# A change to a kernel

A Trainium2 kernel in raw Bass. Each change is traced through the code before it is run; then its result is given, and at the end why.

## The inputs

From the reference program:

~~~python
D_MODEL = 1024
BATCH = 1
SEQ = 256
DEPTH = 1
DEC_BATCH = 1
DEC_SEQ = 1024
PAST_LEN = 256
GRID_W = 64
N_HEADS = 8
HEAD_DIM = 64
V_DIM = 2 * HEAD_DIM
ATTN_WIDTH = N_HEADS * V_DIM
D_HYENA = D_MODEL // 2
HYENA_ORDER = 2
FILTER_EMB = 33
FILTER_HIDDEN = 64
D_FF = 4 * D_MODEL
ROPE_THETA = 10000.0
EPS = 1e-6
Q_BLOCK = 128
DECAY_TARGET = 1e-2
FAST_DECAY_PCT = 0.3
SLOW_DECAY_PCT = 1.5
Q_COLS = N_HEADS * 2 * HEAD_DIM
K_COLS = N_HEADS * 2 * HEAD_DIM
V_COLS = N_HEADS * V_DIM
HY_COLS = 3 * D_HYENA
GATE_COLS = 2 * D_MODEL
IN_COLS = Q_COLS + K_COLS + V_COLS + HY_COLS + GATE_COLS
SPLITS = (Q_COLS, Q_COLS + K_COLS, Q_COLS + K_COLS + V_COLS, Q_COLS + K_COLS + V_COLS + HY_COLS)
kernel_name = "diff_hyena_prefix_dit_step"
~~~

The reference program's inputs, by name, type and shape:

~~~text
x_prompt: float32 [1, 256, 1024]
x_sample: float32 [1, 1024, 1024]
cache_k: float32 [1, 1, 256, 8, 2, 64]
cache_v: float32 [1, 1, 256, 8, 128]
c: float32 [1, 1024]
c_ctx: float32 [1024]
w_ada: float32 [1, 1024, 6144]
b_ada: float32 [1, 6144]
norm1_g: float32 [1, 1024]
norm2_g: float32 [1, 1024]
w_in: float32 [1, 1024, 6656]
lam_q1: float32 [1, 64]
lam_k1: float32 [1, 64]
lam_q2: float32 [1, 64]
lam_k2: float32 [1, 64]
attn_subln_g: float32 [1, 128]
conv_w: float32 [1, 3, 1536]
conv_b: float32 [1, 1536]
filt_w1: float32 [1, 33, 64]
filt_b1: float32 [1, 64]
filt_w2: float32 [1, 64, 64]
filt_b2: float32 [1, 64]
filt_w3: float32 [1, 64, 2048]
filt_freq: float32 [1, 64]
hy_bias: float32 [1, 2, 512]
w_br_attn: float32 [1, 1024, 1024]
w_br_hy: float32 [1, 512, 1024]
w_out: float32 [1, 1024, 1024]
w_up: float32 [1, 1024, 4096]
w_down: float32 [1, 4096, 1024]
final_g: float32 [1024]
~~~

## The kernel

This version passes the check below. Parts that the changes do not touch are left out, as marked.

~~~python
from contextlib import ExitStack, contextmanager
import math
import numpy as np
import concourse.bass as bass
from concourse import mybir
F32 = mybir.dt.float32
F32R = mybir.dt.float32r
ALU = mybir.AluOpType
ACT = mybir.ActivationFunctionType
AX = mybir.AxisListType
P = 128
D = 1024
KD = D // P
CTX, LAT, PAST = 256, 1024, 256
T = CTX + LAT
TT = T // P
SEGS = [(0, CTX), (CTX, LAT)]
CHUNKS = [(0, 256), (256, 512), (768, 512)]
NC = len(CHUNKS)
# ... lines 20 to 23 left out
FF = 4 * D
# ... lines 25 to 27 left out
Q_U, K_U, U_U, G_U = 8, 8, 12, 16
# ... lines 29 to 59 left out
def products(pe, out, w_hi, w_lo, x_hi, x_lo, first, last, loose=False):
# ... lines 61 to 64 left out
    at, m = CHUNKS[c]
# ... lines 66 to 76 left out
def stage_heads(nc, g, h_hi, h_lo, ahead_at, ahead_hi, ahead_lo):
# ... lines 78 to 85 left out
    with stage(nc, "hd") as st:
# ... lines 87 to 129 left out
        def _(sp):
            def load(j):
                if j >= AHEAD + 2:
                    sp.wait_ge(lo_done, j - 1 - AHEAD)
                src = g.d["w_proj"][j // 2 + j % 2 * Q_U] if j < N_QK else g.d["w_v"][j - N_QK]
                sp.dma_start(raw[j % 2][:], src).then_inc(raw_in[j % 2], 16)
# ... lines 136 to 153 left out
            for n in range(N_QK):
# ... lines 155 to 159 left out
                sp.wait_ge(evac, (n + 1) * NC)
# ... lines 161 to 197 left out
        def _(act):
            def weights(j):
                act.wait_ge(raw_in[j % 2], 16 * ((j - AHEAD) // 2 + 1))
                if QUARTERS <= j < N_QK + QUARTERS:
                    act.wait_ge(out_mm, NC * (j - QUARTERS + 1))
                elif j == N_QK + NB * QUARTERS - 1:
                    act.wait_ge(out_mm, QK_O + TT)
                elif j >= N_QK + QUARTERS:
                    act.wait_ge(quarter, j - N_QK - QUARTERS + 1)
                act.activation(w_hi[j % QUARTERS][:], raw[j % 2][:], ACT.Copy).then_inc(hi_done, 1)
# ... lines 208 to 217 left out
            for n in range(N_QK):
# ... lines 219 to 224 left out
                for c, (at, m) in enumerate(CHUNKS):
                    to = at + PAST if n % 2 and c else at
                    act.wait_ge(out_mm, n * NC + c + 1)
# ... lines 228 to 238 left out
        def _(pool):
            def weights(j):
                pool.wait_ge(hi_done, j + 1 - AHEAD)
                pool.tensor_tensor(w_lo[j % QUARTERS][:], raw[j % 2][:], w_hi[j % QUARTERS][:], ALU.subtract
                                   ).then_inc(lo_done, 1)
# ... lines 244 to 353 left out
def stage_attention(nc, g, h_hi, h_lo, w_hi, w_lo, l0_all, ss_all):
# ... lines 355 to 367 left out
    with stage(nc, "at") as st:
# ... lines 369 to 376 left out
        st.sb("first", [P, 4 * KD * P])
# ... lines 378 to 403 left out
        def _(sp):
            def load(j):
                if j >= AHEAD + 2:
                    sp.wait_ge(lo_done, j - 1 - AHEAD)
                sp.dma_start(raw[j % 2][:], g.d["w_proj"][N_QK + j]).then_inc(raw_in[j % 2], 16)
# ... lines 409 to 419 left out
            for u in range(STEPS):
# ... lines 421 to 424 left out
                if n is not None and n >= U_U:
                    sp.wait_ge(evac, NC * (n + 1))
# ... lines 427 to 450 left out
        def _(pool):
# ... lines 452 to 458 left out
            def weights(j):
                pool.wait_ge(hi_done, j + 1 - AHEAD)
                pool.tensor_tensor(w_lo[j % 2][:], raw[j % 2][:], w_hi[j % 2][:], ALU.subtract).then_inc(lo_done, 1)
# ... lines 462 to 471 left out
        def _(pe):
            def projection():
                for n in range(N):
                    if n >= AHEAD:
                        pe.wait_ge(lo_done, n + 1 - AHEAD)
                    for c, (at, m) in enumerate(THIRDS):
                        if n or c:
                            pe.wait_ge(evac, n * NC + c)
# ... lines 480 to 545 left out
        def _(act):
            def weights(j):
                act.wait_ge(raw_in[j % 2], 16 * ((j - AHEAD) // 2 + 1))
                if j >= 2:
                    act.wait_ge(out_mm, NC * (j - 1))
                act.activation(w_hi[j % 2][:], raw[j % 2][:], ACT.Copy).then_inc(hi_done, 1)
            def evacuate(x):
# ... lines 553 to 561 left out
                parts = [(0, m, 0 if n >= U_U else 2)] if c or n >= U_U else [(0, CTX, 1), (CTX, m - CTX, 2)]
# ... lines 563 to 566 left out
            def weigh_middle(n):
# ... lines 568 to 571 left out
                act.wait_ge(evac, NC * (n + 1))
# ... lines 573 to 678 left out
LAT_FT, CTX_FT = LAT // P, CTX // P
FTILES = LAT_FT + CTX_FT
HALF_T = [LAT // 2 // P, CTX // 2 // P]
# ... lines 682 to 697 left out
def filter_units():
    ctx = [(LAT_FT + j, c) for j in range(CTX_FT) for c in range(2)]
    low = [j for j in range(LAT_FT) if j % 2 == 0 and j < LAT_FT // 2 or LAT_FT // 2 <= j < 3 * LAT_FT // 4]
# ... lines 701 to 717 left out
def stage_head(nc, g, h_hi, h_lo, h_at):
# ... lines 719 to 722 left out
    RUN_AT = [x for x, (_, part) in enumerate(RUNS_OF) if part != "even"] + [R]
# ... lines 724 to 738 left out
    with stage(nc, "fd") as st:
        x_at = st.place()
        x_hi, x_lo = (st.sb(f"x{n}", [P, NL, CH], F32R) for n in ("hi", "lo"))
        xc_hi, xc_lo = (st.sb(f"xc{n}", [P, NX, CH], F32R) for n in ("hi", "lo"))
# ... lines 743 to 749 left out
        at = h_at
# ... lines 751 to 771 left out
        at = x_at + 4 * NL * CH
# ... lines 773 to 965 left out
        def _(pool):
# ... lines 967 to 974 left out
            def lower(i, low):
                src, x = SPLITS[i]
                pool.wait_ge(split_hi, i + 1)
                pool.tensor_tensor(lo_of(x), src, hi_of(x), ALU.subtract).then_inc(low, 1)
# ... lines 979 to 1016 left out
        def _(pe):
# ... lines 1018 to 1061 left out
            def unit(m):
# ... lines 1063 to 1075 left out
                parts = [ops] if RUN_AT[u + 1] - RUN_AT[u] == 1 else [ops[2:], ops[:2]]
# ... lines 1077 to 1151 left out
        def _(act):
# ... lines 1153 to 1173 left out
            def first_split(p):
                act.wait_ge(made, PAIR_ORDER.index((0, p)) + 1)
                for i in range(FIRST_AT[p], FIRST_AT[p + 1]):
                    upper(i)
            def square(k):
                act.wait_ge(*x_landed(k))
                act.activation(stream[k % STREAM][:], stream[k % STREAM][:], ACT.Square).then_inc(squared, 1)
# ... lines 1181 to 1188 left out
            def odd_split(p):
                act.wait_ge(made, PAIR_ORDER.index((1, p)) + 1)
# ... lines 1191 to 1193 left out
            def shift(k):
# ... lines 1195 to 1203 left out
                act.wait_ge(shifted, POOL_LOWS.index(k) + 1)
# ... lines 1205 to 1259 left out
            act.wait_ge(made, PAIR_ORDER.index((1, 0)) + 1)
# ... lines 1261 to 1476 left out
def stored_columns(mirror, tile):
    first, L, tile = (CTX, LAT, tile) if tile < HALF_T[0] else (0, CTX, tile - HALF_T[0])
    first += mirror * (L // 2)
    return slice(first + tile * P, first + (tile + 1) * P)
def folded_columns(mirror, tile):
    if not mirror:
        return stored_columns(mirror, tile)
    first, L, tile = (CTX, LAT, tile) if tile < HALF_T[0] else (0, CTX, tile - HALF_T[0])
# ... lines 1485 to 1504 left out
def stage_hyena(nc, g, z, v_at):
    JOBS = [(mirror, tile) for tile in range(HT) for mirror in range(2)]
    LAT_JOBS = 2 * HALF_T[0]
    with stage(nc, "hy") as st:
# ... lines 1509 to 1521 left out
        x1 = [st.over(f"x1{c}", spec_at + c * 4 * T, [P, T]) for c in range(2)] + [
# ... lines 1523 to 1540 left out
        def _(sp):
# ... lines 1542 to 1550 left out
            for c in range(2, CHT):
                sp.dma_start(x1[c][:], g.convT[CHT + c]).then_inc(x1_in, 16)
# ... lines 1553 to 1556 left out
            for c in range(2):
                sp.dma_start(x1[c][:], g.convT[CHT + c]).then_inc(x1_in, 16)
# ... lines 1559 to 1567 left out
        def _(pe):
# ... lines 1569 to 1600 left out
            def forward(o, j, c, tiles, last):
                hi, lo = (e_hi, e_lo) if even_tile(j) == (c == 0) else (o_hi, o_lo)
                unit, at = (2 * j + c, 0) if j < LAT_FT else (FWD_U - 1, 2 * (j - LAT_FT) + c - HALF_T[0])
                m = o * NU + unit
                first = 0 if j < LAT_FT else HALF_T[0]
# ... lines 1606 to 1614 left out
            for o in range(2):
# ... lines 1616 to 1634 left out
                for i in range(HT):
# ... lines 1636 to 1642 left out
                    for x, (q, half) in enumerate(PARTS):
                        hi, lo = (gs_hi, gs_lo) if half else (gc_hi, gc_lo)
# ... lines 1645 to 1818 left out
def stage_merge(nc, g, z, z_at, l0_all, ss_all, early_at, x2, o_first):
# ... lines 1820 to 1829 left out
    with stage(nc, "mg") as st:
# ... lines 1831 to 1833 left out
        st.sb("early", [P, CHT * T + ON_Z * UNITS * VD])
# ... lines 1835 to 1874 left out
        def _(sp):
# ... lines 1876 to 1892 left out
            for n in range(KD):
# ... lines 1894 to 1897 left out
                if n + 2 < KD:
                    sp.wait_ge(summed, NC * (n + 1))
                    load_gates(n + 2, s)
            sp.wait_ge(mm, NC * (KD - 1))
            sp.dma_start(next_raw[:], g.d["w_tail"][0]).then_inc(next_in, 16)
        @block.scalar
        def _(act):
            def weights(n):
                s = n % 2
                act.wait_ge(raw_in[s], 16 * (n // 2 + 1))
                if n >= 2:
                    act.wait_ge(mm, NC * (n - 1))
                act.activation(w_hi[s][:], raw[s][:], ACT.Copy).then_inc(hi_done, 1)
# ... lines 1911 to 1954 left out
        def _(pool):
            def weights(n):
                pool.wait_ge(hi_done, n + 1)
                pool.tensor_tensor(w_lo[n % 2][:], raw[n % 2][:], w_hi[n % 2][:], ALU.subtract).then_inc(lo_done, 1)
            weights(0)
            weights(1)
            for n in range(KD):
                for c, (at, m) in enumerate(CHUNKS):
                    pool.wait_ge(gated, n * NC + c + 1)
# ... lines 1964 to 1966 left out
                    elif c == 0 and n == KD - 1:
                        pool.wait_ge(summed, NC * n)
# ... lines 1969 to 1976 left out
            pool.wait_ge(summed, NC * KD)
        @block.tensor
        def _(pe):
# ... lines 1980 to 2024 left out
            for n in range(1, KD):
                pe.wait_ge(lo_done, n + 1)
                for c in range(NC):
                    pe.wait_ge(gated, (n - 1) * NC + c + 1)
# ... lines 2029 to 2032 left out
        def _(dve):
# ... lines 2034 to 2075 left out
            for n in range(KD):
                dve.wait_ge(sig, n + 1)
                for c, (at, m) in enumerate(CHUNKS):
                    dve.wait_ge(mm, n * NC + c + 1)
# ... lines 2080 to 2089 left out
PARTS_OF = [(0, 2), (1, 3)]
OUT_BANKS = 5
GEMM_BANKS = 4
W_SLOTS = 4
GT = 4
GROUPS = FF // P // GT
PAIRS_UP = FF // P // 2
HK = KD // 2
def out_jobs():
    jobs = [(n, n, c) for n in range(KD) for c in (0, 1)]
    jobs += [(KD + n, n, 2) for n in range(KD)]
    jobs += [(2 * KD + n, n, 3) for n in range(KD)]
    return jobs
def up_products():
    begun = [(0, i, g) for i in (1, 2) for g in range(2)]
    first = [(0, i, 0) for i in (5, 6, 3, 7, 4)]
    early = [(1, 1, 0), (1, 2, 0)]
    second = [(0, i, 1) for i in (5, 6, 3, 7, 4)]
# ... lines 2108 to 2114 stand in the diff
    for i in range(GROUPS):
        last = i == GROUPS - 1
        if last:
            jobs += [(GT * i + n // 2, n, c) for c in C_ORDER for n in range(KD)]
        else:
            jobs += [(GT * i + n // 2, n, c) for n in range(KD) for c in range(NC)]
    return jobs
def stage_tail(nc, g, from_at, m_row, rows_to, next_at, next_raw, next_hi, next_lo):
    OUTS, DOWNS = out_jobs(), down_jobs()
    UPS, EMPTIED = up_products()
    N_OUT = 3 * KD
    N_DOWN = GT * GROUPS
    LAST_OUT = {j: x for x, (j, _, _) in enumerate(OUTS)}
    LAST_DOWN = {j: x for x, (j, _, _) in enumerate(DOWNS)}
    FIRST_LAST = len(DOWNS) - NC * KD
    UP_AT = {job: x for x, job in enumerate(UPS)}
    COPIED = {job: n + 1 for n, job in enumerate(x for x in EMPTIED if x[1] in (1, 5, 6))}
    RECTIFIED = {job: n + 1 for n, job in enumerate(x for x in EMPTIED if x[1] == 4)}
    MIXED = {job: n + 1 for n, job in enumerate(x for x in EMPTIED if x[1] in (2, 3, 7))}
    GROUP_AT = {1: (0, 0), 2: (0, 1), 5: (1, 0), 6: (1, 1), 3: (2, 0), 7: (2, 1), 4: (3, 0)}
    M_LATE = [4, 5, 0, 1, 2, 3, 6, 7]
    SQ0, SQ1 = KD, 3 * KD
    with stage(nc, "tl") as st:
# ... lines 2138 to 2147 left out
        x1 = st.over("x1", x_at, [P, KD, T])
        xr = st.over("xr", x_at, [P, KD, T], F32R)
        block_at = [first_at, first_at + KD * 8 * QUADS[0][1], second_at, second_at + KD * 8 * QUADS[2][1]]
        m_hi, m_lo = ([st.over(f"m{x}{c}", block_at[c] + i * 4 * KD * QUADS[c][1], [P, KD, QUADS[c][1]], F32R)
                       for c in range(NQ)] for i, x in enumerate(("hi", "lo")))
        def factor(name, at, w):
            return [st.over(f"{name}{x}", at + i * 4 * HK * w, [P, HK, w], dt)[:]
                    for i, x, dt in ((0, "hi", F32R), (1, "lo", F32R), (1, "whole", F32))]
        f = {}
        t_at = base
        for p, (c, d) in enumerate(PARTS_OF):
            w = QUADS[c][1]
            size = 8 * HK * w
            f["b11", p], f["b21", p] = (factor(f"{n}{p}", block_at[c] + i * size, w) for i, n in enumerate(("b11", "b21")))
            f["b22", p], f["t1", p] = (factor(f"{n}{p}", block_at[d] + i * size, w) for i, n in enumerate(("b22", "t1")))
            f["t2", p], f["t3", p] = (factor(f"{n}{p}", t_at + i * size, w) for i, n in enumerate(("t2", "t3")))
            t_at += 2 * size
            f["t4", p] = [x[:, HK:KD, QUADS[q][0]:QUADS[q][0] + w] for x, q in ((xr, d), (xr, c), (x1, c))]
        FACTOR = {1: "b11", 2: "b21", 5: "t1", 6: "t2", 3: "b22", 7: "t3", 4: "t4"}
        late_at = base + 2 * 8 * HK * QUADS[0][1]
# ... lines 2168 to 2173 left out
        slot_at = [w_at + slot * (1 + s) for s in range(W_SLOTS)]
        w_hi, w_lo = ([st.over(f"w{x}{s}", slot_at[s] + i * 4 * KD * P, [P, KD, P], F32R) for s in range(W_SLOTS)]
                      for i, x in enumerate(("hi", "lo")))
        w_hi1, w_lo1 = (st.over(f"w{x}one", base + 25600 + i * 4 * KD * P, [P, KD, P], F32R)
                        for i, x in enumerate(("hi", "lo")))
        sums_w = st.over("sumsw", slot_at[0], [P, 4, HK, P])
        g_hi, g_lo = ([st.over(f"g{x}{s}", slot_at[s + 1] + i * 4 * KD * P, [P, 2, HK, P], F32R) for s in range(3)]
                      for i, x in enumerate(("hi", "lo")))
        g_hi.append(st.over("ghi3", g3_at, [P, 1, HK, P], F32R))
        g_lo.append(st.over("glo3", g3_at + 4 * HK * P, [P, 1, HK, P], F32R))
        tmp = x1[:, 0:2]
# ... lines 2185 to 2204 left out
        spread, xm_done, shifted, first_h, first_l, t_made, late_h, a_done = (st.sem(x) for x in (
            "spread", "xm_done", "shifted", "first_h", "first_l", "t_made", "late_h", "a_done"))
        x1_out = [st.sem(f"x1_out{s}") for s in range(3)]
        low = {n: st.sem(f"low_{n}") for n in ("b22", "t1", "t2", "t3", "t4")}
# ... lines 2209 to 2212 left out
        u_in = [[st.sem(f"u_in{s}{k}") for k in range(GT)] for s in range(2)]
# ... lines 2214 to 2216 left out
        def quad(c):
            at, m = QUADS[c]
            return slice(at, at + m)
# ... lines 2220 to 2226 left out
        def source(j):
            if j < N_OUT:
                return j % KD
            if j < N_OUT + 2 * PAIRS_UP:
                u = j - N_OUT
                return KD + 2 * GT * (u // GT) + u % GT
            u = j - N_OUT - 2 * PAIRS_UP
            return KD + 2 * GT * (u // GT) + GT + u % GT
        def landed(j):
            return raw_in[j % 2], 16 * (j // 2 + j % 2)
        def up_cols(job):
            _, i, p = job
            return quad(PARTS_OF[p][i in (3, 7)])
        def sum_cols(q):
            if q < SQ0:
                return q, slice(0, MID)
            return q % KD, quad(1 + q // KD)
        def adds_before_sum(q):
            if q < SQ0:
# ... lines 2246 to 2248 left out
        def _(sp):
            def load(j):
                if 3 <= j <= N_OUT + 1:
                    sp.wait_ge(lo_done, j - 2)
                elif N_OUT + 1 < j <= N_OUT + 2 * PAIRS_UP + 1:
                    q = (j - N_OUT) // 2 - 1
                    sp.wait_ge(sums_made, 4 * q + 4)
                    sp.wait_ge(gl_done, 4 * q + (4 if j % 2 else 1))
                elif j > N_OUT + 2 * PAIRS_UP + 1:
                    sp.wait_ge(lo_done, j - 2 - 2 * PAIRS_UP)
                sp.dma_start(raw[j % 2][:], g.d["w_tail"][source(j)]).then_inc(raw_in[j % 2], 16)
            def keep(n, cols, sem):
                sp.dma_start(g.x1[n, :, cols], x1[:, n, cols]).then_inc(sem, 16)
            def store_u(job):
# ... lines 2263 to 2267 left out
                cols = quad(p)
# ... lines 2269 to 2271 left out
            def load_u(group):
# ... lines 2273 to 2276 left out
                for k in range(GT):
                    u = GT * group + k
# ... lines 2279 to 2281 left out
            def load_rows(rows):
                for x in x1_out:
                    sp.wait_ge(x, 16 * KD)
                for k in rows:
                    sp.dma_start(x2[k][:], g.x1[k]).then_inc(row_in[k], 16)
            load(1)
            sp.dma_start(x1[:], g.d["xT"].rearrange("k p t -> p k t")).then_inc(x_in, 16)
            for j in range(2, 6):
                load(j)
            for n in range(KD):
                sp.wait_ge(added, 2 * n + 2)
                keep(n, slice(0, MID), x1_out[0])
                load(n + 6)
            for c in (2, 3):
                for n in range(KD):
                    sp.wait_ge(added, c * KD + n + 1)
                    keep(n, quad(c), x1_out[c - 1])
                    if (c - 1) * KD + n + 6 <= N_OUT + 1:
                        load((c - 1) * KD + n + 6)
# ... lines 2301 to 2308 stand in the diff
                    load(N_OUT + 2 * q + 2)
                elif (i, p) == (5, 0 if q else 1):
                    load(N_OUT + 2 * q + 3)
                if job == (PAIRS_UP - 1, 5, 0):
                    sp.wait_ge(up_mm, UP_AT[PAIRS_UP - 1, 2, 1] + 1)
                    load_u(0)
# ... lines 2315 to 2325 stand in the diff
                for k in range(KD):
                    sp.wait_ge(scaled, j * KD + k + 1)
                    sp.dma_start(g.y[k, :, columns(c)], x2[k][:, columns(c)]).then_inc(stored, 16)
            sp.wait_ge(stored, 16 * NC * KD)
        @block.scalar
        def _(act):
            def out_weights(j):
                if j >= N_OUT:
                    return
                act.wait_ge(*landed(j))
                if j == 2:
                    act.wait_ge(mm, LAST_OUT[0] + 1)
                elif j == 3:
                    act.wait_ge(m_l, 2 * KD + 2)
                elif j in (4, 5):
                    act.wait_ge(m_l, 2 * KD + 4)
                    if j == 5:
                        act.wait_ge(mm, LAST_OUT[0] + 1)
                elif j > 5:
                    act.wait_ge(mm, LAST_OUT[j - W_SLOTS] + 1)
                act.activation(weight_slot(j)[0][:], raw[j % 2][:], ACT.Copy).then_inc(hi_done, 1)
            def down_weights(j):
                if j >= N_DOWN:
                    return
                act.wait_ge(*landed(N_OUT + 2 * PAIRS_UP + j))
                if j == 0:
                    act.wait_ge(gl_done, 4 * PAIRS_UP - 1)
                elif j < W_SLOTS:
                    act.wait_ge(up_mm, UP_AT[PAIRS_UP - 1, (2, 6, 7)[j - 1], 1] + 1)
                else:
                    act.wait_ge(down_mm, LAST_DOWN[j - W_SLOTS] + 1)
                act.activation(w_hi[j % W_SLOTS][:], raw[j % 2][:], ACT.Copy).then_inc(hi_done, 1)
            def up_weights(q, i):
                if q >= PAIRS_UP:
                    return
                if q == 0 and i < 3:
                    act.wait_ge(mm, LAST_OUT[N_OUT - 3 + i] + 1)
                if i == 0:
                    act.wait_ge(*landed(N_OUT + 2 * q))
                    src = raw[0][:].rearrange("p (h k) c -> p h k c", h=2)
                elif i == 3:
                    act.wait_ge(*landed(N_OUT + 2 * q + 1))
                    src = raw[1][:, HK:].rearrange("p (h k) c -> p h k c", h=1)
                else:
                    act.wait_ge(sums_made, 4 * q + 2 * i)
                    src = sums_w[:, 2 * i - 2:2 * i]
                if q:
                    act.wait_ge(up_mm, UP_AT[q - 1, (2, 6, 7, 4)[i], 1] + 1)
                act.activation(g_hi[i][:], src, ACT.Copy).then_inc(gh_done, 1)
            def square(q):
                n, cols = sum_cols(q)
                act.wait_ge(added, adds_before_sum(q))
                if q == 0:
                    act.wait_ge(mm, LAST_OUT[1] + 1)
                if q >= 2:
                    act.wait_ge(summed, q - 1)
                act.activation(sq[q % 2][:, 0:cols.stop - cols.start], x1[:, n, cols], ACT.Square).then_inc(sq_done, 1)
# ... lines 2383 to 2386 left out
            def shift(c, k):
                act.wait_ge(xm_done, c * KD + k + 1)
                act.activation(x1[:, k, quad(c)], x1[:, k, quad(c)], ACT.Identity,
                               bias=g.mod[:, SHIFT2 + k, QUAD_SEG[c]:QUAD_SEG[c] + 1]).then_inc(shifted, 1)
            def first_upper(p, h):
                c = PARTS_OF[p][0]
                act.wait_ge(shifted, c * KD + HK * (h + 1))
                act.activation(f["b21" if h else "b11", p][0], x1[:, HK * h:HK * h + HK, quad(c)], ACT.Copy
                               ).then_inc(first_h, 1)
            def late_upper(name, p):
                d = PARTS_OF[p][1]
                hi, _, src = f[name, p]
                if name == "b22":
                    act.wait_ge(shifted, (d + 1) * KD)
                    src = x1[:, HK:KD, quad(d)]
                else:
                    act.wait_ge(t_made, 4 * p + ("t1", "t2", "t3", "t4").index(name) + 1)
                if name == "t4":
                    act.wait_ge(low["b22"], p + 1)
                act.activation(hi, src, ACT.Copy).then_inc(late_h, 1)
            def empty(job):
                q, i, p = job
                if i in (2, 3, 7):
                    return
                w = QUADS[PARTS_OF[p][0]][1]
                act.wait_ge(up_mm, UP_AT[job] + 1)
                src = up_bank[i][p][:, 0:w]
                if i == 4:
                    if q:
                        act.wait_ge(u_stored[1][p], 16 * q)
                    out = u_out[:, 1, up_cols(job)]
                    act.activation(out, src, ACT.Relu).then_inc(rectified, 1)
                    act.wait_ge(rectified, RECTIFIED[job])
                    act.activation(out, out, ACT.Square).then_inc(squared, 1)
                    return
                if i == 1 and q == 0:
                    act.wait_ge(t_made, 4 * p + 3)
                elif i == 6:
                    act.wait_ge(mixed, MIXED[q, 2, p])
                elif q:
                    act.wait_ge(mixed, MIXED[q - 1, 3 if i == 1 else 7, p])
                act.activation(tmp[:, int(i == 5), quad(p)], src, ACT.Copy).then_inc(copied, 1)
            def prepare(job):
                q, i, p = job
                if (i, p) == (5, 0):
                    up_weights(q + 1, 0)
                elif (i, p) == (6, 1):
                    up_weights(q + 1, 1)
                elif (i, p) == (4, 1):
                    up_weights(q + 1, 2)
                    up_weights(q + 1, 3)
            def split_u(group, part=None):
# ... lines 2439 to 2441 left out
                elif group >= 2:
                    act.wait_ge(down_mm, LAST_DOWN[GT * (group - 1) - 1] + 1)
                for k in range(GT) if part is None else part:
                    act.wait_ge(u_in[s][k], 16 * (group // 2 + 1))
                    act.activation(u_hi[s][:, k], u_raw[s][:, k], ACT.Copy).then_inc(u_h, 1)
            def final_square(y, n, cols):
# ... lines 2448 to 2450 left out
                elif y == 0:
                    act.wait_ge(u_l, 2 * GROUPS - 2)
                    act.wait_ge(u_l2, 2 * GROUPS - 2)
                act.activation(fsq[:, y % 2, cols], x2[n][:, cols], ACT.Square).then_inc(sq_done, 1)
            for k in range(KD):
                for c in (0, 1):
                    act.activation(m_hi[c][:, k], m_row[k][:, quad(c)], ACT.Copy).then_inc(m_h, 1)
                if k == 2:
                    out_weights(1)
            for i, k in enumerate(M_LATE):
                for c in (2, 3):
                    act.activation(m_hi[c][:, k], m_row[k][:, quad(c)], ACT.Copy).then_inc(m_h, 1)
                if i in (1, 3):
                    out_weights(2 + i // 2)
            for n in range(KD):
                out_weights(n + W_SLOTS)
                square(n)
            at = [slice(c.start // P, c.stop // P) for c in map(quad, range(NQ))]
            deviation(0, at[0])
            deviation(1, at[1])
            out_weights(KD + W_SLOTS)
            out_weights(KD + W_SLOTS + 1)
            for k in range(KD):
                shift(0, k)
            out_weights(KD + W_SLOTS + 2)
            for h in range(2):
                first_upper(0, h)
            for k in range(KD):
                shift(1, k)
# ... lines 2480 to 2493 stand in the diff
                    deviation(2, at[2])
                elif j >= 2:
                    for k in range(4 * j - 8, 4 * j - 4):
                        shift(2, k)
                square(2 * KD + j)
            late_upper("b22", 0)
            late_upper("t1", 0)
            square(2 * KD + 4)
            up_weights(0, 0)
            late_upper("t2", 0)
# ... lines 2504 to 2530 stand in the diff
                    down_weights(0)
                    down_weights(1)
                    split_u(0, (0, 1))
                elif job == (PAIRS_UP - 1, 6, 1):
                    split_u(0, (2, 3))
            down_weights(2)
            down_weights(3)
            split_u(1)
            for x, (j, n, c) in enumerate(DOWNS):
                if LAST_DOWN[j] == x:
                    down_weights(j + W_SLOTS)
                    if j % GT == GT - 1 and j // GT + 2 < GROUPS:
                        split_u(j // GT + 2)
# ... lines 2544 to 2549 left out
            deviation(NQ + NC - 1, tiles(C_ORDER[-1]))
        @block.gpsimd
        def _(pool):
            def weights(j):
                if j >= N_OUT + N_DOWN:
                    return
                pool.wait_ge(hi_done, j)
                hi, lo = weight_slot(j)
                s = j % 2
                pool.tensor_tensor(lo[:], raw[s][:], hi[:], ALU.subtract).then_inc(lo_done, 1)
            def up_weights(q, i):
                if q >= PAIRS_UP:
                    return
                pool.wait_ge(gh_done, 4 * q + i + 1)
                if i == 0:
                    src = raw[0][:].rearrange("p (h k) c -> p h k c", h=2)
                elif i == 3:
                    src = raw[1][:, HK:].rearrange("p (h k) c -> p h k c", h=1)
# ... lines 2568 to 2581 stand in the diff
                    pool.wait_ge(up_mm, UP_AT[PAIRS_UP - 1, 3, 1] + 1)
                elif group == 1:
                    for p in range(2):
                        for r in range(2):
                            pool.wait_ge(u_stored[r][p], 16 * PAIRS_UP)
                else:
                    pool.wait_ge(down_mm, LAST_DOWN[GT * (group - 1) - 1] + 1)
                for k in (1, 3):
                    pool.wait_ge(u_h, GT * group + k + 1)
# ... lines 2591 to 2615 stand in the diff
                weights(N_OUT + j)
                if j % GT == 3 and j // GT + 1 < GROUPS:
                    lower_u(j // GT + 1)
            pool.wait_ge(lo_done, N_OUT - 1 + N_DOWN)
        @block.tensor
        def _(pe):
            def out_free(x):
                if x >= OUT_BANKS:
                    pe.wait_ge(added, x - OUT_BANKS + 1)
            def out_part(x, k):
                j, n, c = OUTS[x]
                hi, lo = weight_slot(j)
                return products(pe, bank[x % OUT_BANKS][:, 0:QUADS[c][1]], hi[:, k], lo[:, k], m_hi[c][:, k],
# ... lines 2629 to 2644 left out
            def up(job):
                q, i, p = job
                w = QUADS[PARTS_OF[p][0]][1]
                s, at = GROUP_AT[i]
                pe.wait_ge(gl_done, 4 * q + s + 1)
                if q == 0:
                    if i in (1, 2):
                        pe.wait_ge(first_l, 2 * p + i)
                    else:
                        pe.wait_ge(low[FACTOR[i]], p + 1)
# ... lines 2655 to 2671 left out
                hi, lo, _ = f[FACTOR[i], p]
                for k in range(HK):
                    mm_ = products(pe, up_bank[i][p][:, 0:w], g_hi[s][:, at, k], g_lo[s][:, at, k], hi[:, k], lo[:, k],
                                  i in (1, 2, 5) and k == 0, i in (4, 2, 3) and k == HK - 1, True)
                mm_.then_inc(up_mm, 1)
            def down_free(x):
                if x >= GEMM_BANKS:
                    pe.wait_ge(f_added, x - GEMM_BANKS + 1)
                else:
                    pe.wait_ge(mixed, MIXED[PAIRS_UP - 1, 3 if x >= 2 else 2, 1])
            def down(x):
# ... lines 2683 to 2686 left out
                pe.wait_ge(lo_done, N_OUT + j)
# ... lines 2688 to 2737 left out
            token_sums(1, NQ + NC - 1, SQ1 + KD * NC, tiles(C_ORDER[-1]))
            spread_out(1, NQ + NC - 1, tiles(C_ORDER[-1]))
        @block.vector
        def _(dve):
            def out_add(x):
                _, n, c = OUTS[x]
                dve.wait_ge(mm, x + 1)
                s = QUAD_SEG[c]
                dve.scalar_tensor_tensor(out=x1[:, n, quad(c)], in0=bank[x % OUT_BANKS][:, 0:QUADS[c][1]],
                                         scalar=g.mod[:, GATE1 + n, s:s + 1], in1=x1[:, n, quad(c)],
                                         op0=ALU.mult, op1=ALU.add).then_inc(added, 1)
            def sum_up(q):
                _, cols = sum_cols(q)
                dve.wait_ge(sq_done, q + 1)
                src = sq[q % 2][:, 0:cols.stop - cols.start]
                if q in (0, KD, 2 * KD):
                    dve.tensor_copy(acc[:, cols], src).then_inc(summed, 1)
                else:
                    dve.wait_ge(summed, q)
                    dve.tensor_tensor(acc[:, cols], acc[:, cols], src, ALU.add).then_inc(summed, 1)
# ... lines 2758 to 2768 left out
            def modulate(c, k):
# ... lines 2770 to 2773 left out
                dve.scalar_tensor_tensor(out=x1[:, k, quad(c)], in0=x1[:, k, quad(c)], scalar=a[:, k, s:s + 1],
                                         in1=norm_bank[c][:, 0:m], op0=ALU.mult, op1=ALU.mult).then_inc(xm_done, 1)
            def tokens(name, p):
                c, d = PARTS_OF[p]
                top, bottom = x1[:, 0:HK], x1[:, HK:KD]
                t1, t2 = f["t1", p][2], f["t2", p][2]
                if name == "t1":
                    dve.wait_ge(shifted, d * KD + HK)
                    ins = dve.tensor_tensor(t1, top[:, :, quad(d)], top[:, :, quad(c)], ALU.subtract)
                elif name == "t3":
                    ins = dve.tensor_tensor(f["t3", p][2], bottom[:, :, quad(d)], top[:, :, quad(d)], ALU.subtract)
                elif name == "t2":
                    dve.wait_ge(shifted, d * KD + KD)
                    dve.wait_ge(t_made, 4 * p + 1)
                    ins = dve.tensor_tensor(t2, bottom[:, :, quad(d)], t1, ALU.subtract)
                else:
                    dve.wait_ge(t_made, 4 * p + 2)
                    dve.wait_ge(first_l, 2 * p + 2)
                    ins = dve.tensor_tensor(bottom[:, :, quad(c)], bottom[:, :, quad(c)], t2, ALU.subtract)
                ins.then_inc(t_made, 1)
            def first_lower(p, h):
# ... lines 2795 to 2803 stand in the diff
                    return
                for s in range(2):
                    dve.wait_ge(*landed(N_OUT + 2 * q + s))
                if q:
                    dve.wait_ge(gl_done, 4 * q - 1)
                else:
                    dve.wait_ge(mm, LAST_OUT[N_OUT - W_SLOTS] + 1)
                a11, a12 = raw[0][:, 0:HK], raw[0][:, HK:]
                a21, a22 = raw[1][:, 0:HK], raw[1][:, HK:]
                s1, s2, s4, s3 = (sums_w[:, i] for i in range(4))
                dve.tensor_tensor(s1, a21, a22, ALU.add).then_inc(sums_made, 1)
                dve.wait_ge(sums_made, 4 * q + 1)
                dve.tensor_tensor(s2, s1, a11, ALU.subtract).then_inc(sums_made, 1)
                dve.wait_ge(sums_made, 4 * q + 2)
                dve.tensor_tensor(s4, a12, s2, ALU.subtract).then_inc(sums_made, 1)
                dve.tensor_tensor(s3, a11, a21, ALU.subtract).then_inc(sums_made, 1)
            def empty(job):
                q, i, p = job
                if i in (1, 5, 6, 4):
                    return
                w = QUADS[PARTS_OF[p][0]][1]
                r = int(i == 7)
                out = u_out[:, r, up_cols(job)]
                dve.wait_ge(up_mm, UP_AT[job] + 1)
                dve.wait_ge(copied, COPIED[q, {2: 1, 3: 6, 7: 5}[i], p])
                if q and i in (2, 7):
                    dve.wait_ge(u_stored[r][p], 16 * q)
                dve.tensor_tensor(out, up_bank[i][p][:, 0:w], tmp[:, r, quad(p)], ALU.add).then_inc(mixed, 1)
                dve.wait_ge(mixed, MIXED[job])
                dve.scalar_tensor_tensor(out=out, in0=out, scalar=0.0, in1=out, op0=ALU.max, op1=ALU.mult
                                         ).then_inc(made, 1)
            def lower_u(group, part=(0, 2)):
                s = group % 2
                if group == 0:
                    dve.wait_ge(up_mm, UP_AT[PAIRS_UP - 1, 3, 1] + 1)
                elif group == 1:
                    for p in range(2):
                        for r in range(2):
                            dve.wait_ge(u_stored[r][p], 16 * PAIRS_UP)
                else:
                    dve.wait_ge(down_mm, LAST_DOWN[GT * (group - 1) - 1] + 1)
                for k in part:
                    dve.wait_ge(u_h, GT * group + k + 1)
                    dve.tensor_tensor(u_lo[s][:, k], u_raw[s][:, k], u_hi[s][:, k], ALU.subtract).then_inc(u_l2, 1)
            def down_add(x):
# ... lines 2849 to 2851 left out
                if x < NC * KD:
                    dve.wait_ge(row_in[n], 16)
                else:
                    dve.wait_ge(f_added, x - NC * KD + 1)
# ... lines 2856 to 2858 left out
            def final_sum(y, cols, first):
                dve.wait_ge(sq_done, SQ1 + y + 1)
                if first:
# ... lines 2862 to 2878 left out
            for k in range(KD):
                for c in (0, 1):
                    dve.wait_ge(m_h, 2 * k + c + 1)
                    dve.tensor_tensor(m_lo[c][:, k], m_row[k][:, quad(c)], m_hi[c][:, k], ALU.subtract).then_inc(m_l, 1)
            dve.wait_ge(a_done, 1)
            for i, k in enumerate(M_LATE):
                for c in (2, 3):
                    dve.wait_ge(m_h, 2 * KD + 2 * i + c - 1)
                    dve.tensor_tensor(m_lo[c][:, k], m_row[k][:, quad(c)], m_hi[c][:, k], ALU.subtract).then_inc(m_l, 1)
                if i == 4:
                    dve.wait_ge(x_in, 16)
                    out_add(0)
                    out_add(1)
            for n in range(1, KD):
                out_add(2 * n)
                out_add(2 * n + 1)
                sum_up(n - 1)
            sum_up(KD - 1)
            scale_of(0, quad_tiles(0))
            scale_of(1, quad_tiles(1))
            out_add(2 * KD)
            out_add(2 * KD + 1)
            for k in range(KD):
                modulate(0, k)
            out_add(2 * KD + 2)
            for k in range(KD):
                modulate(1, k)
            out_add(2 * KD + 3)
            for h in range(2):
                first_lower(0, h)
            sum_up(SQ0)
            out_add(2 * KD + 4)
# ... lines 2911 to 2921 stand in the diff
                out_add(3 * KD + n)
                sum_up(2 * KD + n - 1)
                for k in range(4 * n - 4, 4 * n):
                    modulate(2, k)
            out_add(3 * KD + 3)
            sum_up(2 * KD + 2)
            tokens("t1", 0)
            out_add(3 * KD + 4)
            sum_up(2 * KD + 3)
            tokens("t2", 0)
# ... lines 2932 to 2962 stand in the diff
                if job == (PAIRS_UP - 1, 2, 1):
                    lower_u(0, (0,))
                elif job == (PAIRS_UP - 1, 7, 1):
                    lower_u(0, (2,))
# ... lines 2967 to 2973 stand in the diff
                y = x - FIRST_LAST
                b, n = divmod(y, KD)
                down_add(x)
                if y:
                    before, k = divmod(y - 1, KD)
                    final_sum(y - 1, columns(C_ORDER[before]), k == 0)
                if b and n == 1:
                    scale_of(NQ + b - 1, tiles(C_ORDER[b - 1]))
                if b and 3 <= n < KD - 1:
                    for k in (2 * n - 6, 2 * n - 5):
                        finish(b - 1, k)
            final_sum(NC * KD - 1, columns(C_ORDER[-1]), False)
            scale_of(NQ + NC - 1, tiles(C_ORDER[-1]))
            for k in range(KD):
                finish(NC - 1, k)
def build(nc, d, scratch="Internal"):
# ... lines 2990 to 3002 left out
    g.u, g.x1 = dram("s_u", (FF // P, P, T)), dram("s_x1", (KD, P, T))
    g.y, g.new_k, g.new_v = d["y"], d["new_k"], d["new_v"]
    with stage(nc, "all") as st:
# ... lines 3006 to 3013 left out
        with stage(nc, "h") as hs:
            h_at = hs.place()
            h_hi = hs.sb("hi", [P, KD, T], F32R)
            h_lo = hs.sb("lo", [P, KD, T], F32R)
            ahead = stage_head(nc, g, h_hi, h_lo, h_at)
            first = stage_heads(nc, g, h_hi, h_lo, *ahead)
            v_at = stage_attention(nc, g, h_hi, h_lo, *first, l0_all, ss_all)
        with stage(nc, "z") as zs:
            z_at = zs.place()
            z = [zs.sb(n, [P, HT, CH]) for n in ("F", "M")]
            early = stage_hyena(nc, g, z, v_at)
            handed = stage_merge(nc, g, z, z_at, l0_all, ss_all, *early)
# ... lines 3026 to 3048 left out
def frequencies(L):
    if L == CTX:
        return np.concatenate([np.arange(0, L, 2), np.arange(1, L, 2)])
    low = [np.arange(at, L // 2, step) for at, step in ((0, 4), (2, 4), (1, 2))]
# ... lines 3053 to 3065 left out
def two_parts(a):
    a = np.ascontiguousarray(a, dtype=np.float32)
    hi = rounded(a)
# ... lines 3069 to 3181 left out
~~~

## The check

Each version is built for the chip and then run in the instruction-level simulator with its race detector on. The run must end, and the outputs must be finite and agree with the reference within bounds. A version can fail by a data race, a semaphore race, a deadlock, NaN or inf, wrong values, a read of memory that it has not written, or a refusal by the build. The simulator fills memory that was never written with NaN and refuses most reads of bytes that still belong to an earlier tile. The race detector takes semaphore waits and drains, with what follows from them, as order. Queue order serves between TensorE's matmuls and transposes, except in the row-tile case below; on another engine it does not order a compute instruction's write after an earlier compute instruction's read, whatever the distance. It also counts as data races, when nothing orders them, two engines on one PSUM bank and 32-partition quadrant, reads included; two matmuls from different row tiles of one tiling mode into one bank and quadrant; and two Pool instructions in which different Q7 cores both read or both write the same 16 partitions, the cores being counted from each operand's start partition. A wait on an engine's compute instruction covers its earlier compute instructions. Most reads of SBUF or PSUM bytes last written under another tensor's name are refused, padding included.

## Change 1, to the kernel above

~~~diff
--- before.py
+++ after.py
@@ -2108,7 +2108,8 @@
     rest = [(q, i, g) for q in range(1, PAIRS_UP) for i in (1, 2, 5, 6, 3, 7, 4) for g in range(2)]
     rest = [x for x in rest if x not in early]
     last = [(PAIRS_UP - 1, i, g) for i in (1, 2, 5, 3, 6, 7, 4) for g in range(2)]
-    parts = [(0, i, 0) for i in (1, 2, 5, 6, 3, 7, 4)] + early + [(0, i, 1) for i in (1, 2, 5, 6, 3, 7, 4)]
+    parts = [(0, i, 0) for i in (1, 2, 5, 6, 3, 7, 4)] + [(0, i, 1) for i in (1, 2)] + early
+    parts += [(0, i, 1) for i in (5, 6, 3, 7, 4)]
     return begun + first + early + second + rest[:-len(last)] + last, parts + rest
 def down_jobs():
     jobs = []
@@ -2301,8 +2302,10 @@
             for job in UPS:
                 q, i, p = job
                 if (q, i, p) == (PAIRS_UP - 1, 3, 0):
+                    load(N_OUT + 2 * PAIRS_UP + 2)
                     sp.wait_ge(up_mm, UP_AT[PAIRS_UP - 1, 3, 1] + 1)
                     load_rows(range(HK))
+                    load(N_OUT + 2 * PAIRS_UP + 3)
                 if i in (3, 4):
                     store_u(job)
                 if (i, p) == (2, 1):
@@ -2315,11 +2318,11 @@
                 elif job == (PAIRS_UP - 1, 7, 1):
                     sp.wait_ge(up_mm, UP_AT[PAIRS_UP - 1, 7, 1] + 1)
                     load_rows(range(HK, KD))
-                    load(N_OUT + 2 * PAIRS_UP + 2)
             first = N_OUT + 2 * PAIRS_UP
             load_u(1)
             for j in range(3, N_DOWN):
-                load(first + j)
+                if j > 3:
+                    load(first + j)
                 if j % GT == 3 and j // GT + 2 < GROUPS:
                     load_u(j // GT + 2)
             for j, c in enumerate(C_ORDER):
@@ -2480,14 +2483,13 @@
             out_weights(KD + W_SLOTS + 3)
             for h in range(2):
                 first_upper(1, h)
-            square(SQ0)
-            square(SQ0 + 1)
-            out_weights(2 * KD)
-            square(SQ0 + 2)
-            for n in range(3, KD):
+            for n in range(4):
                 square(SQ0 + n)
-                if n < 6:
-                    out_weights(2 * KD + n - 2)
+            for n in range(4, KD):
+                if n < KD - 1:
+                    out_weights(KD + W_SLOTS + n)
+                square(SQ0 + n)
+            out_weights(KD + W_SLOTS + KD - 1)
             for j in range(4):
                 out_weights(2 * KD + W_SLOTS + j)
                 if j == 0:
@@ -2504,27 +2506,28 @@
             square(2 * KD + 5)
             late_upper("t3", 0)
             square(2 * KD + 6)
+            square(2 * KD + 7)
             up_weights(0, 1)
-            late_upper("t4", 0)
-            square(2 * KD + 7)
+            empty((0, 1, 0))
             up_weights(0, 2)
             up_weights(0, 3)
             deviation(3, at[3])
-            empty((0, 1, 0))
+            empty((0, 5, 0))
+            late_upper("t4", 0)
             for k in range(KD):
                 shift(3, k)
-                if k == 4:
-                    empty((0, 5, 0))
-            empty((0, 6, 0))
+                if k == 3:
+                    empty((0, 6, 0))
             late_upper("b22", 1)
             prepare((0, 5, 0))
             late_upper("t1", 1)
             late_upper("t2", 1)
             empty((0, 4, 0))
             late_upper("t3", 1)
+            empty((0, 1, 1))
             empty((1, 1, 0))
             late_upper("t4", 1)
-            for job in EMPTIED[9:]:
+            for job in EMPTIED[11:]:
                 empty(job)
                 prepare(job)
                 if job == (PAIRS_UP - 1, 5, 1):
@@ -2568,14 +2571,6 @@
                 else:
                     src = sums_w[:, 2 * i - 2:2 * i]
                 pool.tensor_tensor(g_lo[i][:], src, g_hi[i][:], ALU.subtract).then_inc(gl_done, 1)
-            def late_lower(name, p, at):
-                hi, lo, src = f[name, p]
-                if name == "b22":
-                    src = x1[:, HK:KD, quad(PARTS_OF[p][1])]
-                elif name == "t1":
-                    pool.wait_ge(t_made, 4 * p + 2)
-                pool.wait_ge(late_h, 5 * p + at)
-                pool.tensor_tensor(lo, src, hi, ALU.subtract).then_inc(low[name], 1)
             def lower_u(group):
                 s = group % 2
                 if group == 0:
@@ -2591,25 +2586,18 @@
                     pool.tensor_tensor(u_lo[s][:, k], u_raw[s][:, k], u_hi[s][:, k], ALU.subtract).then_inc(u_l, 1)
             for j in range(1, N_OUT):
                 weights(j)
-            late_lower("b22", 0, 1)
-            up_weights(0, 0)
-            late_lower("t1", 0, 2)
-            up_weights(0, 1)
-            late_lower("t3", 0, 4)
-            up_weights(0, 2)
-            up_weights(0, 3)
+            for i in range(4):
+                up_weights(0, i)
             up_weights(1, 0)
-            late_lower("b22", 1, 1)
-            late_lower("t1", 1, 2)
-            late_lower("t3", 1, 4)
             for i in (1, 2, 3):
                 up_weights(1, i)
             for q in range(2, PAIRS_UP):
                 for i in range(4):
                     up_weights(q, i)
             weights(N_OUT)
+            weights(N_OUT + 1)
             lower_u(0)
-            for j in range(N_OUT + 1, N_OUT + 4):
+            for j in range(N_OUT + 2, N_OUT + 4):
                 weights(j)
             lower_u(1)
             for j in range(4, N_DOWN + GT):
@@ -2795,9 +2783,11 @@
                 hi, lo, _ = f["b21" if h else "b11", p]
                 dve.wait_ge(first_h, 2 * p + h + 1)
                 dve.tensor_tensor(lo, x1[:, HK * h:HK * h + HK, quad(p)], hi, ALU.subtract).then_inc(first_l, 1)
-            def late_lower(name, p, at):
+            def late_lower(name, p):
                 hi, lo, src = f[name, p]
-                dve.wait_ge(late_h, 5 * p + at)
+                if name == "b22":
+                    src = x1[:, HK:KD, quad(PARTS_OF[p][1])]
+                dve.wait_ge(late_h, 5 * p + ("b22", "t1", "t2", "t3", "t4").index(name) + 1)
                 dve.tensor_tensor(lo, src, hi, ALU.subtract).then_inc(low[name], 1)
             def weight_sums(q):
                 if q >= PAIRS_UP:
@@ -2911,11 +2901,12 @@
             sum_up(SQ0 + 1)
             for h in range(2):
                 first_lower(1, h)
+            sum_up(SQ0 + 2)
+            sum_up(SQ0 + 3)
             for n in range(5, KD):
                 out_add(2 * KD + n)
-                sum_up(SQ0 + n - 3)
-            for q in range(2 * KD - 3, 2 * KD):
-                sum_up(q)
+                sum_up(SQ0 + n - 1)
+            sum_up(SQ0 + KD - 1)
             out_add(3 * KD)
             scale_of(2, quad_tiles(2))
             for n in (1, 2):
@@ -2932,31 +2923,39 @@
             tokens("t3", 0)
             out_add(3 * KD + 5)
             sum_up(2 * KD + 4)
+            late_lower("t1", 0)
             tokens("t4", 0)
-            weight_sums(0)
             out_add(3 * KD + 6)
             sum_up(2 * KD + 5)
-            late_lower("t2", 0, 3)
+            out_add(3 * KD + 7)
+            weight_sums(0)
+            late_lower("t2", 0)
             sum_up(2 * KD + 6)
-            late_lower("t4", 0, 5)
-            out_add(3 * KD + 7)
             sum_up(2 * KD + 7)
             scale_of(3, quad_tiles(3))
+            late_lower("b22", 0)
+            late_lower("t3", 0)
             for k in range(KD):
                 modulate(3, k)
                 if k == 3:
                     empty((0, 2, 0))
+                    late_lower("t4", 0)
+                elif k == 5:
+                    empty((0, 3, 0))
+                    empty((0, 7, 0))
             tokens("t1", 1)
             tokens("t2", 1)
+            late_lower("t1", 1)
             tokens("t3", 1)
-            empty((0, 3, 0))
-            empty((0, 7, 0))
             tokens("t4", 1)
-            late_lower("t2", 1, 3)
-            late_lower("t4", 1, 5)
+            late_lower("t2", 1)
+            empty((0, 2, 1))
+            late_lower("b22", 1)
+            late_lower("t3", 1)
+            late_lower("t4", 1)
             empty((1, 2, 0))
             weight_sums(1)
-            for job in EMPTIED[9:]:
+            for job in EMPTIED[11:]:
                 empty(job)
                 if job[1:] == (2, 1) and job[0]:
                     weight_sums(job[0] + 1)
@@ -2967,7 +2966,7 @@
             for x in range(len(DOWNS)):
                 j, n, c = DOWNS[x]
                 if x < FIRST_LAST:
-                    if x % (NC * KD) == 2 and j // GT + 1 < GROUPS:
+                    if x % (NC * KD) == (2 if x >= NC * KD else 15) and j // GT + 1 < GROUPS:
                         lower_u(j // GT + 1)
                     down_add(x)
             for x in range(FIRST_LAST, len(DOWNS)):
~~~

### Trace

1. The diff, in order:
   - `up_products`: `EMPTIED` moves (0,1,1) and (0,2,1) ahead of `early`; `UPS` is unchanged.
   - SP: loads 58 and 59 (`raw[0]`, `raw[1]`) move to job (15,3,0); the old load at (15,7,1) and the j = 3 load go.
   - ACT: `out_weights` 16 to 19 are interleaved differently with `square`.
   - ACT: the order of `late_upper("t4", 0)`, the squares, `up_weights` and the `empty` calls changes; the slice becomes `EMPTIED[11:]`.
   - Pool: `late_lower` is deleted with its waits on `t_made` and `late_h`; `weights(N_OUT + 1)` moves ahead of `lower_u(0)`.
   - DVE: `late_lower` now serves b22, t1, t2, t3 and t4, waiting only on `late_h`; `sum_up`, `weight_sums`, `empty` and `lower_u` move.

2. `EMPTIED` indices. With PAIRS_UP = 16, `parts` holds seven p = 0 jobs, then (0,1,1), (0,2,1), (1,1,0), (1,2,0), so 11 entries precede (0,5,1).
   - `COPIED` gives (0,1,0)=1, (0,5,0)=2, (0,6,0)=3, (0,1,1)=4, (1,1,0)=5. ACT issues exactly that order.
   - `MIXED` gives (0,2,0)=1, (0,3,0)=2, (0,7,0)=3, (0,2,1)=4, (1,2,0)=5. DVE issues that order.
   - `RECTIFIED` starts at (0,4,0)=1. The counts agree with the slices.

3. Does the earlier SP load deadlock or overwrite live data?
   - `load(58)` waits `lo_done` 58-2-32 = 24, which is Pool's `weights(24)`. That waits `hi_done` 24 from `down_weights(0)`, issued after ACT's (15,5,1).
   - In `last`, (15,5,*) precedes (15,3,0), and SP has already issued loads 56 and 57 and `load_u(0)`.
   - `load(59)` waits `lo_done` 25, which Pool now makes before `lower_u(0)`. Its ACT half waits `up_mm` for (15,2,1), an earlier product.
   - `raw[0]` and `raw[1]` are thus read out by ACT and Pool first. `landed(58)` is 16*29 on `raw_in[0]`, with load 56 complete by then. This closes.

4. Do ACT's `out_weights` still advance against DVE's sums?
   - The new calls are n = 4, 5, 6 giving 16, 17, 18, then 19: the same set as before.
   - `out_weights(16)` waits `mm` LAST_OUT[12]+1 = 21. Product x = 20 needs `added` 16, long met.
   - DVE's `sum_up(12)` follows `out_add(21)`; `square(12)` needs `summed` 11, from `sum_up(10)`. At the last trip `sum_up(14)` needs `out_weights(18)`, so `mm` 23, and x = 22 needs `added` 18. No cycle appears. The body of `adds_before_sum` for q >= 8 is left out; the lowest meaningful value for q is the add of its own columns.

5. Does the delayed `late_upper("t4", 0)` form a cycle? It waits `low["b22"]` 1, now made by DVE after `scale_of(3)`. That needs `deviation(3)`, which ACT issues before `late_upper("t4", 0)`. `modulate(3, k)` comes after on DVE, and `shift(3, k)` after on ACT. No cycle.

6. Are `tmp` writes for the moved (0,1,1) safe? `tmp` is `x1[:, 0:2]`, columns quad(1). ACT waits `t_made` 4*1+3 = 7, which covers the DVE reads of the top half by t1(1) and `first_lower(1, h)`. DVE's `empty((0, 2, 1))` waits `copied` 4. This closes. Lines placing `u_out` and the PE bank waits are left out.

7. The moved `late_lower`. `factor` builds `(0,"hi"), (1,"lo"), (1,"whole")`, so lo and whole of one factor share the address `at + 4*HK*w`. Lowering t1 therefore writes over whole t1 in place. Who else reads whole t1? `tokens("t2", p)` does: `dve.tensor_tensor(t2, bottom[:, :, quad(d)], t1, ALU.subtract)`. The deleted Pool code had `elif name == "t1": pool.wait_ge(t_made, 4 * p + 2)`, which waited for that read. The DVE version has no such line.

8. Is the order closed some other way for p = 1? The printed sequence is `tokens("t1", 1)`, `tokens("t2", 1)`, `late_lower("t1", 1)`.
   - t2 raises `t_made` to 6.
   - The lowering waits `late_h` 5+1+1 = 7, ACT's `late_upper("t1", 1)`.
   - That waits `t_made` 4+1 = 5, raised by t1, before t2. ACT's wait on 6 belongs to `late_upper("t2", 1)`, which produces `late_h` 8.

   Nothing waited on follows from the end of t2. Both instructions are on DVE, but queue order there does not order a write after an earlier read for this detector. The Trainium skill's Vector page likewise says the per-op DRAIN is a start-to-start gap and not a data-visibility fence.

9. For p = 0, between `tokens("t2", 0)` and `late_lower("t1", 0)` stand t3, `out_add(29)` and `sum_up(20)`.
   - t3 has no wait.
   - `out_add(29)` waits `mm` 30, whose bank wait is `added` 25.
   - `sum_up(20)` waits `summed` 20, from `sum_up(19)` before t2, and `sq_done` 21. `square(20)` stands on ACT before `late_upper("t2", 0)` and waits `summed` 19.
   - `late_h` 2 follows only `t_made` 1.

   The same gap shows on the printed lines.

10. Are the other in-place lowerings ordered?
   - t2(0): t4 reads whole t2, then `weight_sums(0)` waits `sums_made` 1, raised by a DVE instruction after t4, which covers t4.
   - t2(1): `empty((0, 2, 1))` comes after it, so only `late_h` 8 guards it; that follows `t_made` 6, not t4's `t_made` 8. This is a second unordered write after a read.
   - t3 has no later token reader.
   - b22 writes its lo at its own place. t4's `late_h` 5 follows `t_made` 4.

11. Weighing. Counts, slot reuse and progress hold, so the run should reach these instructions. The missing order in step 8 is there on every schedule: DVE's overwrite of t1 has no wait after t2's read of it. The values would probably still be right, but the race detector should report t1's bytes, most likely first at p = 0. The forecast is a data race.

Verdict before the run: it fails with a data race (chance of passing: 5 in 100).

### Result

The version passed the check. It also gave the right result on a Trainium2 chip.

## Why change 1 passed

A near version read memory that it had not written, or went out of bounds:

~~~text
RuntimeError: Attempt to read data for sbuf tensor tl_t20whole_16571 (id: 238) accessed memory that's potentially conflicting with
  - tl_t20lo_16570 (line 44, 
~~~

From that version to this one:

~~~diff
--- before.py
+++ after.py
@@ -2925,8 +2925,9 @@
             sum_up(2 * KD + 4)
             late_lower("t1", 0)
+            tokens("t4", 0)
             out_add(3 * KD + 6)
             sum_up(2 * KD + 5)
+            out_add(3 * KD + 7)
             weight_sums(0)
-            out_add(3 * KD + 7)
             late_lower("t2", 0)
             sum_up(2 * KD + 6)
@@ -2935,5 +2936,4 @@
             late_lower("b22", 0)
             late_lower("t3", 0)
-            tokens("t4", 0)
             for k in range(KD):
                 modulate(3, k)
@@ -2948,9 +2948,9 @@
             late_lower("t1", 1)
             tokens("t3", 1)
+            tokens("t4", 1)
             late_lower("t2", 1)
             empty((0, 2, 1))
             late_lower("b22", 1)
             late_lower("t3", 1)
-            tokens("t4", 1)
             late_lower("t4", 1)
             empty((1, 2, 0))
~~~

Lo and whole of each factor share an address: `factor` puts both at `at + 4*HK*w`. Once `late_lower` writes `lo`, a read under the `whole` name is refused. `tokens("t4", p)` reads whole t2, so it must come before `late_lower("t2", p)`, and `tokens("t2", p)` must come before `late_lower("t1", p)`. The new DVE list keeps both orders for p = 0 and 1.

The near version had `tokens("t4", 0)` after `late_lower("t2", 0)`, and likewise for p = 1. Its message names `tl_t20whole` read against `tl_t20lo`, which fits that p = 0 read. The deciding name rule comes from the check's text and the message; the shared address comes from the code.

The write after read on DVE passed. Why is not fully pinned. The kernel before the change already had the same pattern: `tokens("t4", 1)` directly before `late_lower("t2", 1, 3)`, whose wait on `late_h` 8 reaches only `t_made` 6. One likely reason is that `late_lower` itself reads the bytes it overwrites. On the chip, the Vector page says the next op does not start until the pipe empties, but adds that an op that is not held starts earlier, so this alone does not settle the order. That page's warning about no visibility fence concerns read after write.

The trace in hindsight. Step 11 went wrong: it turned the missing order of step 8 into the forecast of a data race. The semaphore counts of steps 8 to 10 are right, but step 8's "queue order there does not order a write after an earlier read for this detector" was taken as enough for a certain report. It was not tested on lowering, which reads `src` at the very bytes it writes. The diff's old lines `tokens("t4", 1)` and `late_lower("t2", 1, 3)` have the pattern that step 10 called a second unordered write, in a kernel that passes; that should have lowered the certainty. The same pattern remains in the new version and passes.

Step 8 also cited the no-fence warning, which the Vector page gives for read after write, for a write after read. Step 7 found the shared address, and step 10 noted that t4 reads whole t2 first, but neither turned this into the name check that separates this version from the near one.

To carry over. When lowering moves between engines and `lo` shares bytes with `whole`, list every reader of `whole` and check that each is issued before the lowering, and that a wait covers each reader on another engine. Before calling an in-place write after read on DVE a certain race, compare it with the same pair in the passing kernel.
